# A change to a kernel

A Trainium2 kernel in Tile. Each change is traced through the code before it is run; then its result is given, and at the end why.

## The inputs

From the reference program:

~~~python
D_MODEL = 1024
BATCH = 1
SEQ = 1024
DEPTH = 2
N_EVEN = (DEPTH + 1) // 2
N_ODD = DEPTH // 2
CHUNK = 64
EPS = 1e-6
RET_HEADS = 4
RET_DV = D_MODEL // 2 // RET_HEADS
RET_DK = RET_DV
ROPE_BASE = 10000.0
GLA_HEADS = 4
GLA_DV = D_MODEL // 2 // GLA_HEADS
GLA_DK = GLA_DV // 2
GLA_RANK = 16
GLA_TAU = 16.0
AB_SIZES = (RET_HEADS * RET_DK, RET_HEADS * RET_DK, RET_HEADS * RET_DV, RET_HEADS * RET_DV,
            GLA_HEADS * GLA_DK, GLA_HEADS * GLA_DK, GLA_HEADS * GLA_DV, GLA_HEADS * GLA_DV,
            GLA_RANK)
AB_IN = sum(AB_SIZES)
HGRN_DK = 128
HGRN_HEADS = D_MODEL // HGRN_DK
HGRN_DV = D_MODEL // HGRN_HEADS
C_IN = 4 * D_MODEL
D_FF = ((8 * D_MODEL // 3 + 255) // 256) * 256
N_EXPERTS = 8
TOP_K = 2
EXPERT_FF = 7 * D_MODEL // 2
OUT_SCALE = (2 * DEPTH) ** -0.5
kernel_name = "hybrid_retnet_gla_hgrn2_moe_trunk"
_drawn_inputs = setup_inputs
def setup_inputs(seed: int = 0) -> dict:
    key = jax.random.key(seed)
    ks = jax.random.split(key, 24)
    f32 = jnp.float32
    def nrm(k, shape, scale):
        return jax.random.normal(k, shape, f32) * scale
    def gain(k, shape):
        return 1.0 + 0.02 * jax.random.normal(k, shape, f32)
    ds = D_MODEL ** -0.5
    return {
        "x": nrm(ks[0], (BATCH, SEQ, D_MODEL), 1.0),
        "positions": jnp.broadcast_to(jnp.arange(SEQ, dtype=jnp.int32), (BATCH, SEQ)),
        "norm_mix_g": gain(ks[1], (DEPTH, D_MODEL)),
        "norm_ffn_g": gain(ks[2], (DEPTH, D_MODEL)),
        "final_norm_g": gain(ks[3], (D_MODEL,)),
        "ab_w_in": nrm(ks[4], (N_EVEN, D_MODEL, AB_IN), ds),
        "gla_w_a2": nrm(ks[5], (N_EVEN, GLA_RANK, GLA_HEADS * GLA_DK), GLA_RANK ** -0.5),
        "gla_b_a2": nrm(ks[6], (N_EVEN, GLA_HEADS * GLA_DK), 0.1),
        "ret_norm_g": gain(ks[7], (N_EVEN, RET_DV)),
        "gla_norm_g": gain(ks[8], (N_EVEN, GLA_DV)),
        "ab_w_out": nrm(ks[9], (N_EVEN, D_MODEL, D_MODEL), ds * OUT_SCALE),
        "ffn_w_gate": nrm(ks[10], (N_EVEN, D_MODEL, D_FF), ds),
        "ffn_w_up": nrm(ks[11], (N_EVEN, D_MODEL, D_FF), ds),
        "ffn_w_down": nrm(ks[12], (N_EVEN, D_FF, D_MODEL), D_FF ** -0.5 * OUT_SCALE),
        "hgrn_lb_logits": nrm(ks[13], (DEPTH, HGRN_HEADS * HGRN_DK), 0.1),
        "c_w_in": nrm(ks[14], (N_ODD, D_MODEL, C_IN), ds),
        "hgrn_norm_g": gain(ks[15], (N_ODD, HGRN_DV)),
        "c_w_out": nrm(ks[16], (N_ODD, D_MODEL, D_MODEL), ds * OUT_SCALE),
        "moe_router": nrm(ks[17], (N_ODD, D_MODEL, N_EXPERTS), ds),
        "moe_w_gate": nrm(ks[18], (N_ODD, N_EXPERTS, D_MODEL, EXPERT_FF), ds),
        "moe_w_up": nrm(ks[19], (N_ODD, N_EXPERTS, D_MODEL, EXPERT_FF), ds),
        "moe_w_down": nrm(ks[20], (N_ODD, N_EXPERTS, EXPERT_FF, D_MODEL), EXPERT_FF ** -0.5 * OUT_SCALE),
    }
def setup_inputs(seed=0):
    import zlib
    import numpy as np
    out = dict(_drawn_inputs(seed))
    spreads = {}
    factors = {'norm_mix_g': 2.733,
     'final_norm_g': 8.992,
     'gla_b_a2': 3.401,
     'ret_norm_g': 22.076,
     'gla_norm_g': 22.535,
     'hgrn_lb_logits': 6.533,
     'hgrn_norm_g': 26.876,
     'norm_ffn_g': 8.0}
    for name, (base, spread) in spreads.items():
        noise = np.random.default_rng([zlib.crc32(name.encode()), seed]).standard_normal(out[name].shape)
        drawn = base * np.exp(spread * noise) if base else spread * noise
        out[name] = __import__('jax').numpy.asarray(drawn.astype(out[name].dtype))
    for name, factor in factors.items():
        out[name] = (out[name] * factor).astype(out[name].dtype)
    return out
~~~

## The kernel

This version passes the check below. Parts that the changes do not touch are left out, as marked.

~~~python
import math
from contextlib import ExitStack, contextmanager
import numpy as np
import concourse.bass as bass
import concourse.tile as tile
from concourse import mybir
from concourse.masks import make_identity
F32 = mybir.dt.float32
F32R = mybir.dt.float32r
I32 = mybir.dt.int32
U32 = mybir.dt.uint32
U8 = mybir.dt.uint8
AF = mybir.ActivationFunctionType
OP = mybir.AluOpType
PSUM = bass.MemoryType.PSUM
T = 1024
D = 1024
HT = 512
P = 128
KB = D // P
D_FF = 2816
E_FF = 3584
N_EXP = 8
CAP = 288
TR = 96
CAPS = (256, 288, 284, 280, 272, 264, 256, 256)
BASE = [sum(CAPS[:r]) for r in range(N_EXP + 1)]
N_MAIN = BASE[N_EXP]
MAX_MORE = 3
N_X = 7
N_ROWS = N_MAIN + N_X * CAP
I_MORE = N_EXP * CAP
I_SPARE = I_MORE + N_X * CAP
N_IDX = -(-(I_SPARE + 2 * T) // P) * P
TILES_SEEN = 6
EPS = 1e-6
LEVELS = (1, 2, 4, 8, 16, 32, 64)
BUFS = {"s": 2, "row": 2, "vg": 4, "xr": 3, "hn": 4, "mxl": 2}
C_DEC, C_QDEC, C_KDEC, C_INV, C_BEF, C_MASK = 0, 512, 1024, 1028, 1029, 1157
N_MASK = P + 64 * 7
def shape_constants():
# ... lines 42 to 48 left out
    lg = np.log1p(-np.exp2(-5.0 - np.arange(4, dtype=np.float64)))
    rel = j[None, :] - j[:, None]
    dec = np.where(rel[:, None, :] >= 0, np.exp(np.maximum(rel, 0)[:, None, :] * lg[None, :, None]), 0.0)
    qdec = np.tile(np.exp((j[None, :] + 1.0) * lg[:, None]).reshape(1, -1), (P, 1))
# ... lines 53 to 55 left out
    f32 = np.concatenate([(dec * sc).reshape(P, -1), qdec, kdec * sc,
                          np.tile(inv, 2)[:, None],
# ... lines 58 to 60 left out
class Trunk:
    def __init__(self, tc, ins, consts, scratch, out):
        self.tc, self.nc = tc, tc.nc
        self.i, self.c, self.s, self.out = ins, consts, scratch, out
        self.n = 0
        self.late = []
        self.hold = ()
    def nm(self, base):
        self.n += 1
        return f"{base}{self.n}"
    def pool(self, name, bufs=1, psum=False, **kw):
        kw |= dict(space=PSUM) if psum else {}
        return self.tc.tile_pool(name=self.nm(name), bufs=bufs, reuse_waits="tile", **kw)
    def t(self, pool, shape, tag, bufs=None, dt=F32):
        return pool.tile(shape, dt, name=self.nm(tag), tag=tag, bufs=bufs or BUFS.get(tag))
    def pj(self, shape):
        return self.t(self.pp, shape, "pj")
    def dn(self, shape):
        return self.t(self.pp, shape, "dn")
    def defer(self, ticks, f, *a):
        self.late.append([ticks, f, a])
    def tick(self):
        for e in self.late:
            e[0] -= 1
        go = [e for e in self.late if e[0] <= 0]
        self.late = [e for e in self.late if e[0] > 0]
        with self.tc.issue_after(self.last_mm.ins):
            for _, f, a in go:
                f(*a)
    def flush(self):
        while self.late:
            self.tick()
    def bcast_rows(self, ap, n, parts=P):
        return bass.AP(tensor=ap.tensor, offset=ap.offset, ap=[[0, parts], [1, n]])
    def unit(self, src, pool=None):
        nc = self.nc
        if pool is None:
            pool = self.wps[self.wn % len(self.wps)]
            self.wn += 1
        wp, nst, nhl = pool
        shape = [P, src.shape[1], src.shape[2]]
        st = self.t(wp if nst else self.wps[0][0], shape, "wst", nst or self.wps[0][1])
        nc.sync.dma_start(st, src)
        hi, lo = (self.t(wp, shape, t, nhl, F32R) for t in ("whi", "wlo"))
        with ExitStack() as behind:
            for ins in self.hold:
                behind.enter_context(self.tc.issue_after(ins.ins))
            act = nc.scalar.activation(hi, st, AF.Copy)
            dve = nc.vector.tensor_tensor(lo, st, hi.bitcast(F32), op=OP.subtract)
        self.mark = act, dve
        return hi, lo
    def piece(self, w, c0, n=256, rows=4):
        wv = w.rearrange("(k p) c -> p k c", p=P)
        return [self.unit(wv[:, k:k + rows, c0:c0 + n]) for k in range(0, KB, rows)]
    def mm3(self, ps, l, r, start, stop):
        mm = self.nc.tensor.matmul
        mm(ps, l[0], r[0], start=start, stop=False)
        mm(ps, l[0], r[1], start=False, stop=False)
        self.last_mm = mm(ps, l[1], r[0], start=False, stop=stop)
    def fm(self, pc, banks, xs):
        for u in range(2):
            for b in range(2):
                for n, x in enumerate(xs):
                    for k in range(4):
                        w = [a[:, k, b * P:(b + 1) * P] for a in pc[u]]
                        self.mm3(banks[b][n], w, [a[:, 4 * u + k, :] for a in x],
                                 u == 0 and k == 0, u == 1 and k == 3)
    def tm(self, ps, x, t, pc, order=None):
        rows = KB // len(pc)
        order = order or range(KB)
        for k in order:
            s = slice(t * P, (t + 1) * P)
            self.mm3(ps, [a[:, k, s] for a in x], [a[:, k % rows, :] for a in pc[k // rows]],
                     k == order[0], k == order[-1])
    def rstd(self, ss, n, parts=P):
        nc = self.nc
        r = self.t(self.cp, [P, 4], "rstd", 6)[:parts, :n]
        nc.gpsimd.tensor_scalar(r, ss, 1.0, EPS, op0=OP.mult, op1=OP.add)
        self.last_pow = nc.gpsimd.tensor_tensor(r, r, self.mhalf[:parts, :n], op=OP.pow)
        return r
    def norm_rows(self, pool, tag, h, gain, parts=P):
        nc = self.nc
        hn = self.t(pool, [P, D], tag)[:parts]
        ss = self.t(self.cp, [P, 1], "ss1", 4)[:parts]
        nc.scalar.activation(hn, h, AF.Square, scale=1.0 / 32.0, accum_out=ss)
        r = self.rstd(ss, 1, parts)
        nc.vector.scalar_tensor_tensor(hn, h, r, gain[:parts], op0=OP.mult, op1=OP.mult)
        return hn
    def rows_to_fm(self, ptile, rows, dst, t, blocks=((0, 4, 1.0), (4, 4, 1.0))):
        nc = self.nc
        for b, n, gain in blocks:
            ps = ptile([P, 4, P])[:, :n, :]
            for k in range(n):
                nc.tensor.transpose(ps[:, k, :], rows[:, (b + k) * P:(b + k + 1) * P], self.ident)
            hi, lo = (a[:, b:b + n, t * P:(t + 1) * P] for a in dst)
            nc.scalar.activation(hi, ps, AF.Copy, scale=gain)
            nc.vector.scalar_tensor_tensor(lo, ps, gain, hi.bitcast(F32), op0=OP.mult, op1=OP.subtract)
    def half(self):
        return tuple(self.t(self.hnp, [P, KB, HT], t, 2, F32R) for t in ("xhi", "xlo"))
    def gain_rows(self, pool, tag, ap):
        g = self.t(pool, [P, D], tag)
        self.nc.sync.dma_start(g, self.bcast_rows(ap, D))
        return g
    def build(self, upto=9):
        nc, tc = self.nc, self.tc
        with ExitStack() as ctx:
# ... lines 167 to 170 left out
            self.ident = cp.tile([P, P], F32, name="ident")
            make_identity(nc, self.ident)
            self.mhalf = cp.tile([P, 4], F32, name="mhalf")
            nc.gpsimd.memset(self.mhalf, -0.5)
            with self.pool("hnp") as self.hnp:
# ... lines 176 to 183 left out
                if upto < 3:
                    return
                self.rp = ctx.enter_context(self.pool("route", side="right"))
                with self.mix_pool(1):
                    oT = self.mix_c(x, pc)
# ... lines 189 to 193 left out
    def small_loads(self):
        nc, cp, i = self.nc, self.cp, self.i
        self.hgain = cp.tile([P, 3], F32, name="hgain")
        for n, k in enumerate(("ret_norm_g", "gla_norm_g", "hgrn_norm_g")):
            nc.sync.dma_start(self.hgain[:, n:n + 1], i[k].rearrange("o p -> p o"))
        self.lgt = cp.tile([P, 2, 8], F32, name="lgt")
        nc.sync.dma_start(self.lgt, i["hgrn_lb_logits"].rearrange("l (h p) -> p l h", p=P))
    def lower_bound(self):
        nc, cp, lgt = self.nc, self.cp, self.lgt
        m = cp.tile([P, 8], F32, name="lbm")
        nc.vector.tensor_tensor(m, lgt[:, 0], lgt[:, 1], op=OP.max)
        e = cp.tile([P, 2, 8], F32, name="lbe")
# ... lines 206 to 210 left out
        self.lb = cp.tile([P, 8], F32, name="lb")
        nc.vector.tensor_tensor(self.lb, e[:, 1], m, op=OP.mult)
        self.oml = cp.tile([P, 8], F32, name="oml")
        nc.vector.tensor_scalar(self.oml, self.lb, -1.0, 1.0, op0=OP.mult, op1=OP.add)
        self.omls = cp.tile([P, 8], F32, name="omls")
        nc.vector.tensor_scalar(self.omls, self.oml, P ** -0.5, None, op0=OP.mult)
    @contextmanager
    def mix_pool(self, layer):
        with self.pool("att") as self.ap:
            self.layer = layer
            self.mk = self.ap.tile([P, N_MASK], U8, name=f"mk{layer}")
            self.A = [self.ap.tile([P, 8, P], F32, name=f"A{layer}_{n}", tag=f"A{n}") for n in range(2)]
            yield
    def att_consts(self):
        nc = self.nc
        mf = self.t(self.ap, [P, N_MASK], "row", 1 + self.layer)
        nc.sync.dma_start(mf, self.c["f32"][:, C_MASK:])
        nc.gpsimd.tensor_copy(self.mk, mf)
        for a in self.A:
            nc.gpsimd.memset(a, 0.0)
    def qk(self):
        return self.t(self.ap, [P, T], "qk", (4, 5)[self.layer])
    def qq(self):
        return self.t(self.ap, [P, 2, T + T // 2], "qq", 2 - self.layer)
    def proj_fm(self, w, c0, x, evac):
        pc = self.piece(w, c0)
        banks = [[self.pj([P, HT]) for _ in range(2)] for _ in range(2)]
        self.fm(pc, banks, x)
        evac(banks)
    def proj_tm(self, w, c0, x, dst, func, pc=None):
        pc = pc or self.piece(w, c0)
        for t in range(8):
            ps = self.pj([P, 256])
            self.tm(ps, x[t // 4], t % 4, pc)
            self.nc.scalar.activation(dst[t // 4][:, t % 4, :], ps, func)
    def vg(self):
        return [self.t(self.ap, [P, 4, 256], "vg", 4) for _ in range(2)]
    def ck(self, t, c):
        return t[:, c * P:(c + 1) * P]
    def scores_gated(self, units):
        nc = self.nc
        def rows():
            for u in units:
                for Q, p0, p1, a in u["Q"]:
                    yield u, Q, p0, p1, self.A[a]
        def mask(a, n, shape):
            m = self.mk[:, a:a + n]
            return m[:, None, :].to_broadcast([P] + shape) if len(shape) == 2 else \
                m.rearrange("p (b i) -> p b i", i=shape[2])[:, None, :, :].to_broadcast([P] + shape)
# ... lines 260 to 275 left out
        for n, s in enumerate(LEVELS):
            nb = 64 // s
            M = P - s if s >= 32 else P
# ... lines 279 to 323 left out
    def keys_to_rows(self, src, scale=1.0):
        nc = self.nc
        dst = self.t(self.ap, [P, 8, P], "kt", 1 + self.layer)
        for hb in range(2):
            ps = self.dn([P, 4, P])
            for c in range(4):
                nc.tensor.transpose(ps[:, c, :], self.ck(src, 4 * hb + c), self.ident)
            nc.scalar.activation(dst[:, 4 * hb:4 * hb + 4, :], ps, AF.Copy, scale=scale)
        return dst
    def state(self):
        return self.t(self.ap, [P, 8, P], "s", 2)
    def states(self, KT, V, vc, decay):
        nc = self.nc
        S = self.state()
# ... lines 338 to 347 left out
        return S
    def heads_out(self, heads, V, G, sink):
        nc, ap = self.nc, self.ap
        for hb in range(2):
# ... lines 352 to 370 left out
    def to_dram(self, col):
        od = self.s["o"].rearrange("(t p) d -> p t d", p=P)
        def sink(hb, ost):
            self.nc.gpsimd.dma_start(od[:, 4 * hb:4 * hb + 4, col:col + 256], ost)
        return sink
    def o_halves(self, spans, blocks):
        oT = [self.half(), self.half()]
        for t in range(8):
            o = self.qk()
            for a, b in spans:
                self.nc.sync.dma_start(o[:, a:b], self.s["o"][t * P:(t + 1) * P, a:b])
            self.rows_to_fm(self.dn, o, oT[t // 4], t % 4, blocks)
        return oT
    def to_halves(self, oT, k0, gain):
        nc = self.nc
        def sink(hb, ost):
            for b in range(2):
                ps = self.dn([P, 4, P])
                for t in range(4):
                    nc.tensor.transpose(ps[:, t, :], ost[:, t, b * P:(b + 1) * P], self.ident)
                hi, lo = (a[:, k0 + b, :].rearrange("p (t i) -> p t i", t=4) for a in oT[hb])
                nc.scalar.activation(hi, ps, AF.Copy, scale=gain)
                nc.vector.scalar_tensor_tensor(lo, ps, gain, hi.bitcast(F32), op0=OP.mult, op1=OP.subtract)
        return sink
    def ab_consts(self):
        nc, ap, cp = self.nc, self.ap, self.cp
        cst = ap.tile([P, C_INV + 1], F32, name="rcst")
        nc.sync.dma_start(cst, self.c["f32"][:, :C_INV + 1])
        wa2 = cp.tile([16, 256], F32, name="wa2")
        nc.sync.dma_start(wa2, self.i["gla_w_a2"][0])
        ba2 = cp.tile([P, 2], F32, name="ba2")
        nc.sync.dma_start(ba2, self.i["gla_b_a2"].rearrange("o (b p) -> p (o b)", p=P))
        return cst, wa2, ba2
    def mix_ab(self, x):
# ... lines 405 to 415 left out
        G = self.vg()
        bt = ap.tile([P, 8, 16], F32, name="bt")
# ... lines 418 to 441 left out
        def ev_q(banks):
            for b in range(2):
                for hf in range(2):
                    for a in range(2):
                        r = slice(64 * a, 64 * a + 64)
                        nc.vector.tensor_copy(qs[b][r, a, hf * HT:(hf + 1) * HT], banks[b][hf][r])
        def ev_k(banks):
            for b in range(2):
                for hf in range(2):
                    nc.scalar.activation(ks[b][:, hf * HT:(hf + 1) * HT], banks[b][hf], AF.Copy, scale=64 ** -0.5)
# ... lines 452 to 474 left out
        for pr in (1, 0):
            u = dict(QQ=qs[pr], Q=[(qs[pr][:, a], 64 * a, 64 * a + 64, a) for a in range(2)],
                     K=ks[pr], f=fs[pr], T=self.t(ap, [P, HT], "tt", 2))
            self.scores_gated([u])
            V = self.vg()
            self.proj_tm(w, 2560 + 256 * pr, x, V, AF.Copy)
            if pr == 0:
                G = self.vg()
                self.proj_tm(w, 3072, x, G, AF.Silu)
            KT = self.keys_to_rows(ks[pr])
            S = self.state()
# ... lines 486 to 499 left out
        for pr in range(2):
            Q, K = self.qq(), [self.qk() for _ in range(2)]
            Q = [Q[:, a, :T] for a in range(2)]
            for base, dst in ((0, Q), (512, K)):
                def ev(X, dst=dst):
                    for hf in range(2):
                        s = slice(hf * HT, (hf + 1) * HT)
                        for b in range(2):
                            t = self.t(ap, [P, HT], "t2", 2)
                            nc.vector.tensor_tensor(dst[b][:, s], X[b][hf], cos[:, s], op=OP.mult)
                            for a in range(2):
                                i, o = slice(64 * a, 64 * a + 64), slice(64 - 64 * a, 128 - 64 * a)
                                nc.vector.tensor_tensor(t[o], X[b][hf][i], sin[i, s], op=OP.mult)
                            nc.gpsimd.tensor_tensor(dst[b][:, s], dst[b][:, s], t, op=OP.add)
# ... lines 514 to 525 left out
            V, G = self.vg(), self.vg()
            self.proj_tm(w, 1024 + 256 * pr, x, V, AF.Copy)
            heads = []
            for a in range(2):
                hd = 2 * pr + a
                KT = self.keys_to_rows(K[a], kdec[:, hd:hd + 1])
                S = self.states(KT, V, slice(P * a, P * a + P), lambda c, hd=hd: self.c["cdec"][hd])
# ... lines 533 to 581 left out
    def mix_c(self, x, pc):
# ... lines 583 to 585 left out
        for pr in range(4):
            def vgp(which, pc=None):
                t = self.vg()
                self.proj_tm(w, (2048, 3072)[which] + 256 * pr, x, t, (AF.Copy, AF.Silu)[which], pc)
                return t
            if pr == 0:
                V = vgp(0, pc)
                self.att_consts()
                G = vgp(1)
            QQ = self.qq()
            us = [dict(QQ=QQ[:, a:a + 1], Q=[(QQ[:, a], 0, P, a)], K=self.qk(), f=self.qk(),
                       T=self.t(ap, [P, HT], "tt", 2)) for a in range(2)]
            def ev_q(banks):
                for b in range(2):
                    for hf in range(2):
                        nc.scalar.activation(QQ[:, b, hf * HT:(hf + 1) * HT], banks[b][hf], AF.Silu)
            def ev_f(banks):
                for b in range(2):
                    h = 2 * pr + b
                    for hf in range(2):
                        f, k = (us[b][n][:, hf * HT:(hf + 1) * HT] for n in ("f", "K"))
                        nc.scalar.activation(f, banks[b][hf], AF.Sigmoid)
                        nc.scalar.activation(k, banks[b][hf], AF.Sigmoid, scale=-1.0)
                        nc.vector.tensor_scalar(f, f, self.oml[:, h:h + 1], self.lb[:, h:h + 1],
                                                op0=OP.mult, op1=OP.add)
                        nc.vector.tensor_scalar(k, k, self.omls[:, h:h + 1], None, op0=OP.mult)
# ... lines 612 to 614 left out
            if pr:
                V = vgp(0)
            heads = []
            for a in range(2):
                u = us[a]
                S = self.states(self.keys_to_rows(u["K"]), V, slice(P * a, P * a + P),
                                lambda c, u=u: u["t"][:, c:c + 1])
                heads.append((self.A[a], lambda c, u=u, S=S: [(self.ck(u["Q"][0][0], c), S[:, c, :])]))
            if pr:
                G = vgp(1)
# ... lines 625 to 629 left out
    def outproj(self, w, src, oT, w2, pairs, done):
        nc = self.nc
        wv = w.rearrange("(k p) c -> p k c", p=P)
        wu = [[None] * 4 for _ in range(2)]
        for i, k in enumerate(pairs):
            for n in range(2):
                wu[n][k] = self.unit(wv[:, 2 * k:2 * k + 2, n * HT:(n + 1) * HT], self.wps[0] if i < 2 else w2)
        order = [2 * k + b for k in pairs for b in range(2)]
        for t in range(8):
            h = self.t(self.op, [P, D], "h", 6)
            nc.sync.dma_start(h, src[t * P:(t + 1) * P, :])
            for n in range(2):
                ps = self.pj([P, HT])
                self.tm(ps, oT[t // 4], t % 4, wu[n], order)
                hc = h[:, n * HT:(n + 1) * HT]
                nc.vector.tensor_tensor(hc, hc, ps, op=OP.add)
            self.tick()
            self.defer(1, done, h, t)
    def outproj_ab(self, oT, w2):
        nc = self.nc
        g = self.gain_rows(self.op, "gain", self.i["norm_ffn_g"][0])
        x = [None, None]
        def place(hn, t):
            if t % 4 == 0:
                x[t // 4] = self.half()
            self.rows_to_fm(self.dn, hn, x[t // 4], t % 4)
        def done(h, t):
            nc.gpsimd.dma_start(self.s["h0"][t * P:(t + 1) * P, :], h)
            hn = self.norm_rows(self.op, "hn", h, g)
            self.defer(max(1, 4 * (t // 4) + 3 - t), place, hn, t)
        self.outproj(self.i["ab_w_out"][0], self.i["x"][0], oT, w2, (0, 2, 3, 1), done)
        self.flush()
        return x
    def outproj_c(self, oT, w2):
        nc = self.nc
        g = self.gain_rows(self.op, "gain", self.i["norm_ffn_g"][1])
        with self.tc.issue_after(self.last_pow.ins), self.tc.issue_after(self.mark[1].ins):
            self.router_setup()
        def done(h, t):
            nc.gpsimd.dma_start(self.s["h2"][t * P:(t + 1) * P, :], h)
            hn = self.norm_rows(self.op, "hn", h, g)
            nc.gpsimd.dma_start(self.s["hn2"][t * P:(t + 1) * P, :], hn)
            self.route(hn, t)
        self.outproj(self.i["c_w_out"][0], self.s["h1"], oT, w2, (0, 1, 2, 3), done)
        self.flush()
        self.route_end()
    def ffn(self, x):
        nc, i = self.nc, self.i
        wg, wu, wd = (i[k][0] for k in ("ffn_w_gate", "ffn_w_up", "ffn_w_down"))
        wd = wd.rearrange("(f p) c -> p f c", p=P)
        NF2 = D_FF // 256
        with self.pool("ffn") as fp:
            g = self.gain_rows(fp, "gain", i["norm_mix_g"][1])
            def finish(h, dst, t):
                hn = self.norm_rows(fp, "hn", h, g)
                self.rows_to_fm(self.dn, hn, dst, t)
            for hf in range(2):
                hid = []
# ... lines 688 to 701 left out
                for u in range(4):
# ... lines 703 to 705 left out
                    hs.append(h)
                acc = [(self.dn if n > 3 else self.pj)([P, HT]) for n in range(8)]
                for f2 in range(NF2):
                    hh, hl = (self.t(fp, [P, 2, HT], t, 2, F32R) for t in ("hh", "hl"))
                    nc.scalar.activation(hh, hid[f2], AF.Copy)
                    nc.vector.tensor_tensor(hl, hid[f2], hh.bitcast(F32), op=OP.subtract)
                    for b in range(2):
                        f = 2 * f2 + b
                        wt = self.unit(wd[:, f:f + 1, :])
                        for u in range(4):
                            for n in range(2):
                                self.mm3(acc[2 * u + n], [a[:, b, u * P:(u + 1) * P] for a in (hh, hl)],
                                         [a[:, 0, n * HT:(n + 1) * HT] for a in wt], f == 0, f == 2 * NF2 - 1)
                    self.tick()
                if hf:
                    pc = self.piece(i["c_w_in"][0], 2048)
                for u in range(4):
                    r0 = hf * HT + u * P
                    for n in range(2):
                        hc = hs[u][:, n * HT:(n + 1) * HT]
                        nc.vector.tensor_tensor(hc, hc, acc[2 * u + n], op=OP.add)
                    nc.gpsimd.dma_start(self.s["h1"][r0:r0 + P, :], hs[u])
                    self.defer(1 + u, finish, hs[u], x[hf], u)
            self.flush()
        return pc
    def router_setup(self):
        nc, cp = self.nc, self.rp
        r = self.r = {}
        r["w"] = cp.tile([P, KB, N_EXP], F32, name="wr")
        nc.gpsimd.dma_start(r["w"], self.i["moe_router"][0].rearrange("(k p) e -> p k e", p=P))
        r["before"] = cp.tile([P, P], F32, name="before")
        nc.gpsimd.dma_start(r["before"], self.c["f32"][:, C_BEF:C_BEF + P])
        r["ones"] = cp.tile([P, P], F32, name="ones")
        nc.vector.memset(r["ones"], 1.0)
        self.iota8 = cp.tile([P, N_EXP], F32, name="iota8")
        nc.gpsimd.iota(self.iota8, pattern=[[1, N_EXP]], base=0, channel_multiplier=0,
                       allow_small_or_imprecise_dtypes=True)
        self.tok = cp.tile([P, 8], I32, name="tok")
        nc.gpsimd.iota(self.tok, pattern=[[P, 8]], base=0, channel_multiplier=1)
        self.spare = cp.tile([P, 8, 2], F32, name="spare")
        nc.gpsimd.iota(self.spare, pattern=[[P, 8], [T, 2]], base=I_SPARE, channel_multiplier=1,
                       allow_small_or_imprecise_dtypes=True)
        r["cum"] = cp.tile([P, N_EXP], F32, name="cum")
        nc.vector.memset(r["cum"], 0.0)
        self.rows = cp.tile([P, 8, 2], I32, name="rows")
        self.pick = cp.tile([P, 3, 8, 2], F32, name="pick")
        z = cp.tile([P, N_IDX // P], I32, name="zidx")
        nc.gpsimd.memset(z, 0)
        nc.gpsimd.dma_start(self.s["idx"].rearrange("(p n) o -> p (n o)", p=P), z)
        self.scat = []
    def route(self, hn, t):
        nc, tc, r, cp = self.nc, self.tc, self.r, self.rp
        hT = self.t(self.op, [P, KB, P], "kt", 2)
        for b in range(2):
            ps = self.dn([P, 4, P])
            for k in range(4):
                nc.tensor.transpose(ps[:, k, :], hn[:, (4 * b + k) * P:(4 * b + k + 1) * P], self.ident)
            if b:
                nc.scalar.activation(hT[:, 4 * b:4 * b + 4, :], ps, AF.Copy)
            else:
                nc.vector.tensor_copy(hT[:, 4 * b:4 * b + 4, :], ps)
        ps = self.dn([P, 2, N_EXP])
        for k in range(KB):
            nc.tensor.matmul(ps[:, 0, :], hT[:, k, :], r["w"][:, k, :], start=k == 0, stop=k == KB - 1)
        if t == TILES_SEEN:
            self.first_expert()
        s = self.t(cp, [P, 80], "rs", 2)
        lg, mx, oh1, oh2, oh, pos, jk = (s[:, 8 * n:8 * n + 8] for n in range(7))
        sp, ov = (s[:, 64 + 2 * n:66 + 2 * n] for n in range(2))
        top, ef, pp = (self.pick[:, n, t, :] for n in range(3))
        ix = self.t(cp, [P, 8], "rix", 2, U32)
        nc.vector.tensor_copy(lg, ps[:, 0, :])
        nc.vector.max(mx, lg)
        nc.vector.max_index(ix, mx, lg)
        nc.vector.tensor_copy(top, mx[:, 0:2])
        nc.vector.tensor_copy(ef, ix[:, 0:2])
        nc.vector.tensor_scalar(oh1, self.iota8, ef[:, 0:1], None, op0=OP.is_equal)
        nc.vector.tensor_scalar(oh2, self.iota8, ef[:, 1:2], None, op0=OP.is_equal)
        nc.vector.tensor_tensor(oh, oh1, oh2, op=OP.add)
        nc.tensor.matmul(ps[:, 1, :], r["before"], oh, start=True, stop=False)
        nc.tensor.matmul(ps[:, 1, :], r["ones"], r["cum"], start=False, stop=True)
        nc.vector.tensor_copy(pos, ps[:, 1, :])
        nc.vector.tensor_tensor(r["cum"], r["cum"], oh, op=OP.add)
        for n, o in enumerate((oh1, oh2)):
            nc.vector.scalar_tensor_tensor(jk, o, 1.0, pos, op0=OP.mult, op1=OP.mult, accum_out=pp[:, n:n + 1])
        nc.vector.scalar_tensor_tensor(sp, ef, float(CAP), pp, op0=OP.mult, op1=OP.add)
        nc.vector.tensor_scalar(ov, pp, float(CAP), None, op0=OP.is_ge)
        self.where(self.rows[:, t, :], ov, self.spare[:, t, :], sp)
        for n in range(2):
            st = nc.gpsimd.indirect_dma_start(
                out=self.s["idx"], out_offset=bass.IndirectOffsetOnAxis(ap=self.rows[:, t, n:n + 1], axis=0),
                in_=self.tok[:, t:t + 1], in_offset=None)
            self.unordered(st, self.scat, "every pick has its own row")
    def unordered(self, ins, others, why):
        for o in others:
            self.tc.declare_no_dep(ins.ins, o.ins, reason=why)
        others.append(ins)
    def where(self, out, cond, a, b):
        nc = self.nc
        w = self.t(self.rp, [P] + list(b.shape)[1:], f"wh{len(b.shape)}", 2)[:b.shape[0]]
        nc.vector.tensor_tensor(w, a, b, op=OP.subtract)
        nc.vector.tensor_tensor(w, w, cond, op=OP.mult)
        return nc.vector.tensor_tensor(out, w, b, op=OP.add)
    def first_expert(self):
        nc, cp, r = self.nc, self.rp, self.r
        ps = self.dn([P, N_EXP])
        nc.tensor.matmul(ps, r["ones"], r["cum"], start=True, stop=True)
        s = cp.tile([P, 3, N_EXP], F32, name="few")
        key, mx, self.head = (s[:, n, :] for n in range(3))
        ix = cp.tile([P, N_EXP], U32, name="fewix")
        nc.vector.scalar_tensor_tensor(key, ps, -8.0, self.iota8, op0=OP.mult, op1=OP.subtract)
        nc.vector.max(mx, key)
        nc.vector.max_index(ix, mx, key)
        self.order1 = cp.tile([1, 1], I32, name="order1")
        nc.vector.tensor_copy(self.order1, ix[0:1, 0:1])
        nc.vector.tensor_copy(key[:, 0:1], ix[:, 0:1])
        nc.vector.tensor_scalar(self.head, self.iota8, key[:, 0:1], HEAD, op0=OP.is_equal, op1=OP.mult)
        self.e1 = self.load_index(self.order1)
    def load_index(self, ap):
        return self.nc.values_load(ap, engines={mybir.EngineType.SP}, min_val=0, max_val=N_EXP - 1,
                                   skip_runtime_bounds_check_because=WHY)
    def rank(self):
        nc, cp, r = self.nc, self.rp, self.r
        ps = self.dn([P, N_EXP])
        nc.tensor.matmul(ps, r["ones"], r["cum"], start=True, stop=True)
        s = cp.tile([P, 7, N_EXP], F32, name="rank")
        key, srt, order, xt, run, one, th = (s[:, n, :] for n in range(7))
        self.srt, self.order, self.xt, self.run, self.one = srt, order, xt, run, one
        nc.vector.scalar_tensor_tensor(key, ps, 8.0, self.iota8, op0=OP.mult, op1=OP.subtract)
        nc.vector.tensor_tensor(key, key, self.head, op=OP.add)
        nc.vector.max(srt, key)
        ix = cp.tile([P, N_EXP], U32, name="rankix")
        nc.vector.max_index(ix, srt, key)
        nc.vector.tensor_copy(order, ix)
        self.ordn = cp.tile([1, N_EXP], I32, name="ordn")
        nc.vector.tensor_copy(self.ordn, ix[0:1, :])
        nc.vector.tensor_scalar(srt[:, 0:1], srt[:, 0:1], HEAD, None, op0=OP.subtract)
        q = cp.tile([P, 4, 16], F32, name="q")
# ... lines 844 to 858 left out
        self.over = cp.tile([P, 16], F32, name="over")
        nc.vector.tensor_tensor(self.over, pos, ca, op=OP.subtract)
        self.ov = cp.tile([P, 16], F32, name="ov")
# ... lines 862 to 865 left out
        eg = cp.tile([P, 8, 4], F32, name="eg")
# ... lines 867 to 877 left out
        self.xn = cp.tile([1, N_EXP], I32, name="xn")
        nc.vector.tensor_copy(self.xn, run[0:1, :])
    def route_end(self):
        nc, cp, r = self.nc, self.rp, self.r
        self.gate = cp.tile([P, 8, 2], F32, name="gate")
        e = cp.tile([P, 8, 3], F32, name="ge")
        for n in range(2):
            nc.vector.tensor_tensor(e[:, :, n], self.pick[:, 0, :, n], self.pick[:, 0, :, 0], op=OP.subtract)
        nc.scalar.activation(e[:, :, 0:2], e[:, :, 0:2], AF.Exp)
        nc.vector.tensor_tensor(e[:, :, 2], e[:, :, 0], e[:, :, 1], op=OP.add)
        nc.vector.reciprocal(e[:, :, 2], e[:, :, 2])
        for n in range(2):
            nc.vector.tensor_tensor(self.gate[:, :, n], e[:, :, n], e[:, :, 2], op=OP.mult)
        self.rowf = cp.tile([P, 8, 2], F32, name="rowf")
    def expert_weights(self, e):
        return [self.i[k][0, bass.ds(e, 1)].rearrange("o a b -> (o a) b")
                for k in ("moe_w_gate", "moe_w_up", "moe_w_down")]
    @contextmanager
    def expert_pool(self):
        with self.pool("mx") as self.mp, self.pool("w2") as w2:
            wps = self.wps
            self.wps = [wps[0], wps[0], (w2, 2, 2)]
            yield
            self.wps = wps
# ... lines 902 to 925 left out
    def whole_expert(self, idx0, row0, cap, e):
        w = self.expert_weights(e)
        x = self.tokens(idx0, cap)
        self.down(self.gate_up(x, w), w, self.store_rows(row0), now=True)
    def tokens(self, idx0, cap):
# ... lines 931 to 933 left out
        cuts = [(a, min(tr, cap - a)) for a in range(0, cap, tr)]
# ... lines 935 to 937 left out
        ixs = []
        for j, (a, n) in enumerate(cuts):
            ixs.append((a, n, ix[:n, j:j + 1]))
            xr = self.t(mp, [P, D], "xr", 3)[:n, :]
            nc.gpsimd.indirect_dma_start(out=xr, out_offset=None, in_=self.s["hn2"],
                                         in_offset=bass.IndirectOffsetOnAxis(ap=ix[:n, j:j + 1], axis=0))
            for b in range(2):
                ps = self.pj([P, 4, P])[:, :, :n]
                for k in range(4):
                    nc.tensor.transpose(ps[:, k, :], xr[:, (4 * b + k) * P:(4 * b + k + 1) * P], self.ident[:n, :n])
                hi = xh[:, 4 * b:4 * b + 4, a:a + n]
                nc.scalar.activation(hi, ps, AF.Copy)
                nc.vector.tensor_tensor(xl[:, 4 * b:4 * b + 4, a:a + n], ps, hi.bitcast(F32), op=OP.subtract)
        return xh, xl, ixs
    def gate_up(self, x, w):
        nc, mp = self.nc, self.mp
        NF = E_FF // P
# ... lines 955 to 972 left out
    def down(self, hid, w, sink, now=False):
        nc, mp = self.nc, self.mp
        NF = E_FF // P
        cap = hid[0].shape[2]
        cuts = [c[:2] for c in hid[2]]
        wd = w[2].rearrange("(f p) c -> p f c", p=P)
        if len(cuts) <= 2:
            for ch in range(2):
                acc = [self.dn([P, HT])[:n] for _, n in cuts]
                for fg in range(NF // 2):
                    wt = self.unit(wd[:, 2 * fg:2 * fg + 2, ch * HT:(ch + 1) * HT])
                    for b in range(2):
                        f = 2 * fg + b
                        for j, (a, n) in enumerate(cuts):
                            self.mm3(acc[j], [x[:, f, a:a + n] for x in hid[:2]], [x[:, b, :] for x in wt],
                                     f == 0, f == NF - 1)
                    self.tick()
                for j, (a, n) in enumerate(cuts):
                    if now and ch:
                        sink(ch, j, a, n, acc[j])
                    else:
                        self.defer(3, sink, ch, j, a, n, acc[j])
            if now:
                self.flush()
            return
        def rows(ch, yT):
            for j, (a, n) in enumerate(cuts):
                ps = self.pj([P, 4, P])[:n]
                for d in range(4):
                    nc.tensor.transpose(ps[:, d, :], yT[:, d, a:a + n], self.ident)
                sink(ch, j, a, n, ps.rearrange("p d c -> p (d c)"))
        copies = ()
        for ch in range(2):
            acc = [self.dn([P, CAP])[:, :cap] for _ in range(4)]
            for fg in range(NF // 2):
                self.hold = copies if fg else ()
                wt = self.unit(wd[:, 2 * fg:2 * fg + 2, ch * HT:(ch + 1) * HT])
                self.hold = ()
                for b in range(2):
                    f = 2 * fg + b
                    for d in range(4):
                        self.mm3(acc[d], [a[:, b, d * P:(d + 1) * P] for a in wt], [a[:, f, :] for a in hid[:2]],
                                 f == 0, f == NF - 1)
                self.tick()
            yT = self.t(mp, [P, 4, CAP], "yT", 2)[:, :, :cap]
            copies = [nc.scalar.activation(yT[:, d, :], acc[d], AF.Copy) if d % 2 else
                      nc.vector.tensor_copy(yT[:, d, :], acc[d]) for d in range(4)]
            if now and ch:
                rows(ch, yT)
            else:
                self.defer(2, rows, ch, yT)
        if now:
            self.flush()
    def store_rows(self, row0):
        def sink(ch, j, a, n, ps):
            nc = self.nc
            y = self.t(self.mp, [P, HT], "y", 3)[:n, :]
            nc.scalar.activation(y, ps, AF.Copy)
            nc.gpsimd.dma_start(self.s["ys"][bass.ds(row0 + a, n), ch * HT:(ch + 1) * HT], y)
        return sink
    def precombine_later(self, bound):
        nc, mp, cp = self.nc, self.mp, self.rp
        self.fgain = self.gain_rows(mp, "gain", self.i["final_norm_g"])
        rf = self.rowf
        m, gm = (cp.tile([P, 8, 2], F32, name=n) for n in ("rowm", "gatem"))
        rc = cp.tile([P, 8, 2], I32, name="rowc")
# ... lines 1039 to 1041 left out
        def load(t):
            a = self.t(mp, [P, KB * CAP], "mxh", 2)
            b = self.t(mp, [P, KB * CAP], "mxl", 2)
            h, ys, o = a[:, :D], (a[:, D:2 * D], b[:, :D]), b[:, D:2 * D]
            nc.sync.dma_start(h, self.s["h2"][t * P:(t + 1) * P, :])
            for n in range(2):
                nc.gpsimd.indirect_dma_start(out=ys[n], out_offset=None, in_=self.s["ys"][:bound, :],
                                             in_offset=bass.IndirectOffsetOnAxis(ap=rc[:, t, n:n + 1], axis=0))
            self.defer(1 if t < 5 else 5, add, t, h, ys, o)
        def add(t, h, ys, o):
            act, dve = self.mark
            with self.tc.issue_after(dve.ins), self.tc.issue_after(act.ins):
                for n in range(2):
                    nc.vector.scalar_tensor_tensor(h, ys[n], gm[:, t, n:n + 1], h, op0=OP.mult, op1=OP.add)
                nc.gpsimd.dma_start(self.s["acc"][t * P:(t + 1) * P, :], h)
                ss = self.t(cp, [P, 1], "ss1", 4)
                nc.scalar.activation(o, h, AF.Square, scale=1.0 / 32.0, accum_out=ss)
                nc.vector.scalar_tensor_tensor(o, h, self.rstd(ss, 1), self.fgain, op0=OP.mult, op1=OP.mult)
            nc.gpsimd.dma_start(self.out[0, t * P:(t + 1) * P, :], o)
        for t, n in enumerate((3, 5, 7, 9, 11, 13, 18, 25)):
            self.defer(n, load, t)
    def last_rows(self, ixs, e):
        nc, mp, cp = self.nc, self.mp, self.rp
        acc, gs, dst, sums, done = [], [], [], [], []
        out = self.out[0]
        slot = cp.tile([P, 3], F32, name="slot")
        nc.gpsimd.iota(slot, pattern=[[8 * ixs[0][1], 3]], base=0, channel_multiplier=8,
                       allow_small_or_imprecise_dtypes=True)
        def add(ch, j, n, ps):
            a = acc[j][:, ch * HT:(ch + 1) * HT]
            o = self.t(mp, [P, HT], "y", 3)[:n, :]
            nc.vector.scalar_tensor_tensor(a, ps, gs[j], a, op0=OP.mult, op1=OP.add)
            nc.scalar.activation(o, a, AF.Square, scale=1.0 / 32.0, accum_out=sums[j][:, ch:ch + 1])
            return a
        def sink(ch, j, _, rows, ps):
            gain = self.fgain[:rows, ch * HT:(ch + 1) * HT]
            if ch == 0:
                a = self.t(mp, [P, D], "xr", 3)[:rows, :]
                off = bass.IndirectOffsetOnAxis(ap=ixs[j][2], axis=0)
                nc.gpsimd.indirect_dma_start(out=a, out_offset=None, in_=self.s["acc"], in_offset=off)
                eg = self.t(cp, [P, 4], "egr", 3)[:rows, :]
                nc.gpsimd.indirect_dma_start(out=eg, out_offset=None, in_=self.s["eg"], in_offset=off)
                g = self.t(cp, [P, 4], "gr", 3)[:rows, :]
                for n in range(2):
                    nc.vector.scalar_tensor_tensor(g[:, n:n + 1], eg[:, n:n + 1], float(e), eg[:, 2 + n:3 + n],
                                                   op0=OP.is_equal, op1=OP.mult)
                nc.vector.tensor_tensor(g[:, 2:3], g[:, 0:1], g[:, 1:2], op=OP.add)
                nc.vector.tensor_tensor(g[:, 3:4], slot[:rows, j:j + 1], self.srt[:rows, e:e + 1], op=OP.is_ge)
                d = self.t(cp, [P, 1], "dst", 3, I32)[:rows, :]
                nc.vector.tensor_copy(g[:, 0:1], ixs[j][2])
                nc.vector.scalar_tensor_tensor(d, g[:, 3:4], 4.0 * T, g[:, 0:1], op0=OP.mult, op1=OP.add)
                acc.append(a)
                gs.append(g[:, 2:3])
                dst.append(d)
                sums.append(self.t(cp, [P, 3], "sums", 3)[:rows, :])
                a = add(ch, j, rows, ps)
                nc.vector.tensor_tensor(a, a, gain, op=OP.mult)
                return
            a = add(ch, j, rows, ps)
            ss = sums[j]
            nc.gpsimd.tensor_tensor(ss[:, 2:3], ss[:, 0:1], ss[:, 1:2], op=OP.add)
            r = self.rstd(ss[:, 2:3], 1, rows)
            nc.scalar.activation(acc[j][:, :HT], acc[j][:, :HT], AF.Copy, scale=r)
            nc.vector.scalar_tensor_tensor(a, a, r, gain, op0=OP.mult, op1=OP.mult)
            st = nc.gpsimd.indirect_dma_start(
                out=out, out_offset=bass.IndirectOffsetOnAxis(ap=dst[j][:, :1], axis=0), in_=acc[j], in_offset=None,
                bounds_check=T - 1, oob_is_err=False)
            self.unordered(st, done, "a token has one row in an expert")
        return sink
    def further_tiles(self, nx):
# ... lines 1112 to 1115 left out
        with self.pool("ft") as fp:
            base = fp.tile([P, N_EXP], F32, name="xbase")
            nc.vector.tensor_tensor(base, self.run, self.xt, op=OP.subtract)
            rowx, w = (fp.tile([P, 16], F32, name=n) for n in ("rowx", "xw"))
# ... lines 1120 to 1128 left out
            dst = fp.tile([P, 16], I32, name="xdst")
# ... lines 1130 to 1137 left out
            z = fp.tile([P, HT], F32, name="zrow")
# ... lines 1139 to 1143 left out
            s = fp.tile([1, 3, N_EXP], F32, name="xef")
# ... lines 1145 to 1152 left out
            xe = fp.tile([1, 8], I32, name="xe")
# ... lines 1154 to 1173 left out
WHY = "made on the chip from counts of at most 1024 tokens"
HEAD = 65536.0
SCRATCH = {"o": ([T, D], F32), "h0": ([T, D], F32), "h1": ([T, D], F32), "h2": ([T, D], F32), "hn2": ([T, D], F32),
           "acc": ([T, D], F32), "eg": ([T, 4], F32), "idx": ([N_IDX, 1], I32), "ys": ([N_ROWS, D], F32)}
_INS = ['x', 'positions', 'norm_mix_g', 'norm_ffn_g', 'final_norm_g', 'ab_w_in', 'gla_w_a2', 'gla_b_a2', 'ret_norm_g',
        'gla_norm_g', 'ab_w_out', 'ffn_w_gate', 'ffn_w_up', 'ffn_w_down', 'hgrn_lb_logits', 'c_w_in', 'hgrn_norm_g',
        'c_w_out', 'moe_router', 'moe_w_gate', 'moe_w_up', 'moe_w_down']
def kernel(**inputs):
# ... lines 1182 to 1186 left out
    for name, a in [(n, np.ascontiguousarray(inputs[n])) for n in _INS] + [("f32c", f32c)]:
        arrays[f"in_{name}_dram"] = a
        ins[name] = nc.dram_tensor(f"in_{name}_dram", a.shape, mybir.dt.from_np(a.dtype), kind="ExternalInput").ap()
    scratch = {n: nc.dram_tensor(f"scr_{n}", s, d, kind="Internal").ap() for n, (s, d) in SCRATCH.items()}
    out = nc.dram_tensor("out_0_dram", [1, T, D], F32, kind="ExternalOutput").ap()
# ... lines 1192 to 1196 left out
~~~

## The check

Each version is built for the chip and then run in the instruction-level simulator with its race detector on. The run must end, and the outputs must be finite and agree with the reference within bounds. A version can fail by a data race, a semaphore race, a deadlock, NaN or inf, wrong values, a read of memory that it has not written, or a refusal by the build. The simulator fills memory that was never written with NaN and refuses most reads of bytes that still belong to an earlier tile. Tile gives a tile its slot at its first write; tiles of one tag take their slots in the order in which the code first writes them, while other ready work may be reordered; a deadlock over slots is found when the kernel is built.

## Change 1, to the kernel above

~~~diff
--- before.py
+++ after.py
@@ -136,6 +136,7 @@
         nc = self.nc
         r = self.t(self.cp, [P, 4], "rstd", 6)[:parts, :n]
         nc.gpsimd.tensor_scalar(r, ss, 1.0, EPS, op0=OP.mult, op1=OP.add)
+        self.last_rstd = r
         self.last_pow = nc.gpsimd.tensor_tensor(r, r, self.mhalf[:parts, :n], op=OP.pow)
         return r
     def norm_rows(self, pool, tag, h, gain, parts=P):
@@ -667,9 +668,10 @@
             self.router_setup()
         def done(h, t):
             nc.gpsimd.dma_start(self.s["h2"][t * P:(t + 1) * P, :], h)
+            ps = self.logits(h)
             hn = self.norm_rows(self.op, "hn", h, g)
             nc.gpsimd.dma_start(self.s["hn2"][t * P:(t + 1) * P, :], hn)
-            self.route(hn, t)
+            self.route(ps, self.last_rstd, t)
         self.outproj(self.i["c_w_out"][0], self.s["h1"], oT, w2, (0, 1, 2, 3), done)
         self.flush()
         self.route_end()
@@ -733,6 +735,9 @@
         r = self.r = {}
         r["w"] = cp.tile([P, KB, N_EXP], F32, name="wr")
         nc.gpsimd.dma_start(r["w"], self.i["moe_router"][0].rearrange("(k p) e -> p k e", p=P))
+        gain = cp.tile([P, KB], F32, name="wrg")
+        nc.gpsimd.dma_start(gain, self.i["norm_ffn_g"][1].rearrange("(k p) -> p k", p=P))
+        nc.gpsimd.tensor_tensor(r["w"], r["w"], gain[:, :, None].to_broadcast([P, KB, N_EXP]), op=OP.mult)
         r["before"] = cp.tile([P, P], F32, name="before")
         nc.gpsimd.dma_start(r["before"], self.c["f32"][:, C_BEF:C_BEF + P])
         r["ones"] = cp.tile([P, P], F32, name="ones")
@@ -753,13 +758,13 @@
         nc.gpsimd.memset(z, 0)
         nc.gpsimd.dma_start(self.s["idx"].rearrange("(p n) o -> p (n o)", p=P), z)
         self.scat = []
-    def route(self, hn, t):
-        nc, tc, r, cp = self.nc, self.tc, self.r, self.rp
+    def logits(self, h):
+        nc, r = self.nc, self.r
         hT = self.t(self.op, [P, KB, P], "kt", 2)
         for b in range(2):
             ps = self.dn([P, 4, P])
             for k in range(4):
-                nc.tensor.transpose(ps[:, k, :], hn[:, (4 * b + k) * P:(4 * b + k + 1) * P], self.ident)
+                nc.tensor.transpose(ps[:, k, :], h[:, (4 * b + k) * P:(4 * b + k + 1) * P], self.ident)
             if b:
                 nc.scalar.activation(hT[:, 4 * b:4 * b + 4, :], ps, AF.Copy)
             else:
@@ -767,6 +772,9 @@
         ps = self.dn([P, 2, N_EXP])
         for k in range(KB):
             nc.tensor.matmul(ps[:, 0, :], hT[:, k, :], r["w"][:, k, :], start=k == 0, stop=k == KB - 1)
+        return ps
+    def route(self, ps, rstd, t):
+        nc, tc, r, cp = self.nc, self.tc, self.r, self.rp
         if t == TILES_SEEN:
             self.first_expert()
         s = self.t(cp, [P, 80], "rs", 2)
@@ -774,7 +782,7 @@
         sp, ov = (s[:, 64 + 2 * n:66 + 2 * n] for n in range(2))
         top, ef, pp = (self.pick[:, n, t, :] for n in range(3))
         ix = self.t(cp, [P, 8], "rix", 2, U32)
-        nc.vector.tensor_copy(lg, ps[:, 0, :])
+        nc.vector.tensor_scalar(lg, ps[:, 0, :], rstd, None, op0=OP.mult)
         nc.vector.max(mx, lg)
         nc.vector.max_index(ix, mx, lg)
         nc.vector.tensor_copy(top, mx[:, 0:2])
@@ -991,7 +999,7 @@
                     if now and ch:
                         sink(ch, j, a, n, acc[j])
                     else:
-                        self.defer(3, sink, ch, j, a, n, acc[j])
+                        self.defer(3 if now else 1, sink, ch, j, a, n, acc[j])
             if now:
                 self.flush()
             return
@@ -1058,7 +1066,7 @@
                 nc.scalar.activation(o, h, AF.Square, scale=1.0 / 32.0, accum_out=ss)
                 nc.vector.scalar_tensor_tensor(o, h, self.rstd(ss, 1), self.fgain, op0=OP.mult, op1=OP.mult)
             nc.gpsimd.dma_start(self.out[0, t * P:(t + 1) * P, :], o)
-        for t, n in enumerate((3, 5, 7, 9, 11, 13, 18, 25)):
+        for t, n in enumerate((3, 5, 7, 9, 11, 13, 18, 23)):
             self.defer(n, load, t)
     def last_rows(self, ixs, e):
         nc, mp, cp = self.nc, self.mp, self.rp
~~~

### Trace

1. The hunks, in order.
   - `rstd`: stores the AP `r` (tag "rstd", 6 slots, pool `cp`) as `self.last_rstd`.
   - `outproj_c.done`: calls `self.logits(h)` before `norm_rows`; `route` takes `ps` and `self.last_rstd`.
   - `router_setup`: new tile "wrg" [128, 8] F32 in `rp`, one GpSimd-queue DMA, one in-place GpSimd `tensor_tensor` on `r["w"]`.
   - `route` is split: `logits` keeps the "kt" tile, three "dn" tiles, the transposes of `h`, and the eight matmuls.
   - `route`: the copy `lg <- ps[:, 0, :]` becomes `tensor_scalar` with `rstd`.
   - `down`, two-cut branch: sink delay 3 becomes 1 when not `now`.
   - `precombine_later`: last load tick 25 becomes 23.

2. Algebra. Before, `hn = h * r * gain` and logits = sum over d of `hn[d] * w[d]`. After, `w` is scaled by `gain` and the sum is multiplied by `r`, which is one number per token. The two are equal up to fp32 rounding. Is the index right? `r["w"]` uses "(k p) e -> p k e" and the new tile "(k p) -> p k" with the same p=128, so element [p, k] is feature 128k+p in both. The gain row is `norm_ffn_g[1]`, the row that `g` loads in `outproj_c`. It agrees.

3. Could rounding change a choice of experts? Router weights have scale 1/32, normed rows have gain near 8, so logits are of order 8. An fp32 rounding difference is around 1e-5 or below. For 1024 tokens with gaps of order one between second and third logit, the expected number of flips is about 0.01. The gates come from `pick[:, 0]`, which copies `mx` after the scaling, so the softmax sees true logits. This stays a small residual risk.

4. Is `last_rstd` the right value when read? `self.last_rstd = r` is set before the pow, but it is an AP, not a value. The pow `nc.gpsimd.tensor_tensor(r, r, ...)` is traced before `norm_rows` returns, and the new reader is traced after it, so Tile records the dependency on the pow. Inside `done`, `norm_rows` is the only call of `rstd` between the two, and no tick runs there. For t=0, t=3 and t=7 the pair is therefore of the same tile. The seventh following `rstd` would be needed to return to the slot, and its write waits for the reader.

5. Does any step alter `h` before or after `logits(h)`? `norm_rows` writes `hn` and `ss`, and only reads `h`. The last writer of `h` is `nc.vector.tensor_tensor(hc, hc, ps, op=OP.add)` for n=1, before `self.defer(1, done, h, t)`. `done` runs one tick later and still reads tile t, and a tile's release depends on all its accessors, so tile t is still held. The tensor is complete at the transposes.

6. PSUM in `logits` and `route`. The order of "dn" first writes is: transpose bank b=0, bank b=1, logits bank, then at t=6 the one in `first_expert`. Before, it was the same order. What stands between the logits matmuls and their reader now is `norm_rows` and two DMAs, none of which asks for "dn". A wait circle through the norm would need the norm to wait for `ps` or for its reader; it reads `h` and the gain row, not `ps`. No deadlock closes here.

7. The second group in that bank: `matmul(ps[:, 1, :], r["before"], oh, start=True, stop=False)`. Its start clears written-bits over the whole bank, but not data, as the Trainium skill's PSUM page states. The logits group has ended and `lg` is read before `oh` exists, so the columns of `ps[:, 0, :]` are complete and consumed.

8. Operands of the new read: `tensor_scalar(lg, ps[:, 0, :], rstd, None, op0=OP.mult)` on VectorE. One tensor input from PSUM, a [128, 1] fp32 pointer scalar from SBUF, output in SBUF. The PSUM page limits VectorE to one tensor input from PSUM and does not count pointer scalars. All start at partition 0, so nothing mixes quadrants. Legal.

9. The new GpSimd instruction: inputs `r["w"]` [128, 8, 8] and `gain[:, :, None].to_broadcast(...)`, both SBUF, partition dim 0 stepping one row, last dim step 0 on a read. GpSimd may do this; no PSUM operand is present. Both inputs are written by DMAs traced just above, and the matmuls that read `r["w"]` come later, so Tile orders DMA, multiply and matmul. In place, each output element has its own input element, so order inside the instruction is harmless.

10. The gain DMA has 4-byte runs: 128 × 8 = 1024 elements. The router load beside it has 128 × 8 runs of 32 bytes, also 1024 descriptors, so the descriptor count equals one already carried by that queue. Growth in `rp` is 32 bytes per partition; the total cannot be formed from the printed lines, and the growth is small. Both new GpSimd-queue instructions fall under `issue_after(self.last_pow.ins)`, whose instruction is traced before `router_setup` is called and is earlier in order.

11. Sink delay. Two-cut `down` makes 28 / 2 = 14 ticks per `ch`. Not `now`: ch=0 sinks used to fire at tick 17 of the call, now at tick 15; ch=1 sinks fire one tick after the call's last. Could a sink read an unfinished accumulator? It is traced after the matmul with `stop`, so the read waits. It releases "dn" earlier, which only eases slots: ch=1 takes its two accumulators before that tick, as before. Sinks of ch=0 still precede those of ch=1, so `acc[j]`, `gs[j]` and `sums[j]` exist when ch=1 indexes them.

12. Does the earlier ch=0 sink in `last_rows` gather `s["acc"]` before all adds are traced? Tile 7: load at 25, `defer(5, add)`, so add at 30 before; now 23 and 28. If the last expert is called without `now`, its first sink moves by 2 as well, so the distance to the final add is the same. If it is called with `now`, the sink keeps 3 and the distance grows by 2. Where `precombine_later` is called and the ticks of `gate_up` are left out (`moe`, `gate_up`); the relation does not need the absolute counts, provided both run on the same tick count.

13. Earlier load 7 and the slots "mxh"/"mxl" (2 each). Load 5 at 13, its add at 18; load 6 at 18, its add at 23; load 7 at 23. In tick 23 the list holds load 7 first (queued at the start), then add 6 (queued at tick 18). Load 7 would take the slot of tile 5, whose last readers were traced at tick 18, so it does not wait on add 6. Tick 18 has the same shape: load 6 precedes add 5 and takes the other slot, whose last readers were traced before tick 18. No cycle, as far as these loads go.

14. Do the gathers of `s["ys"]` stay behind the stores? For a two-cut expert just before, the `store_rows` sinks come at tick 1 instead of 3, while load 0 is at 3. Stores move earlier in the trace, never later, so the gather finds them written. The "y" tag of 3 slots is written and read within each sink, which allows reuse.

15. Weighing. No fault was found. The riskiest access is the last expert's gather of `s["acc"]`; the shift of load 7 from 25 to 23 does not move add 7 behind it. Next is the read of `last_rstd`, closed by the pow traced inside `norm_rows`. Residual risk lies in left-out tick counts and routing ties. The forecast is a pass.

Verdict before the run: it passes the check (chance of passing: 88 in 100).

### Result

The version passed the check.

## Why change 1 passed

A near version produced NaN or inf:

~~~text
NonfiniteError: scr_ys has 13824 nan elements, 10.546875% of the runs that the gather moves
~~~

From that version to this one (the hunks that bear on the fault; 8 others are left out):

~~~diff
--- before.py
+++ after.py
@@ -992,5 +1000,5 @@
                         sink(ch, j, a, n, acc[j])
                     else:
-                        self.defer(9, sink, ch, j, a, n, acc[j])
+                        self.defer(3 if now else 1, sink, ch, j, a, n, acc[j])
             if now:
                 self.flush()
~~~

The tightest place is the two-cut branch of `down`: its stores into `s["ys"]` must be traced before the gathers in `precombine_later` that read those rows. Tile draws dependencies in the order in which the code issues accesses, so a gather traced first gets no wait on a later store. The line that keeps this right is `self.defer(3 if now else 1, sink, ch, j, a, n, acc[j])`: without `now`, the `ch` = 1 sinks fire on the next tick, while load 0 is deferred by 3.

The near version had `self.defer(9, ...)`. Its message fits that line: 13824 / 0.10546875 = 131072 = 128 × 1024, one gather of a tile, and 13824 = 27 × 512, so likely 27 rows lacking one `ch` half. The `ch` = 0 sinks fire inside the 14 ticks of `ch` = 1, even at 9; the `ch` = 1 sinks come 9 ticks after the call's last, behind load 0 if `precombine_later` follows that `down` directly (`moe` is left out). The message names the buffer, not the pair. The kernel before the change used 3; a sink queued earlier runs first on an equal tick, which protects it under the same call order.

On a chip. No chip run of this version is shown, and a pass in the simulator leaves that open.

The trace in hindsight. Step 14 decided it: stores at 1 instead of 3, load 0 at 3. It rests on the left-out `moe` for the call order, and step 15 ranked the `s["acc"]` gather as riskiest instead.

Step 4 is false at "The seventh following `rstd`": with 6 slots the sixth following one returns to the slot. Step 6 is false at "`norm_rows` and two DMAs": only the `hn2` store stands there, because the `h2` store precedes `ps = self.logits(h)`; at t=6 `first_expert` comes before the reader as well.

Steps 12 and 13 rest partly on left-out lines; step 3's flip count is a guess. For the inputs run, the pass settles the doubts about ties and `s["acc"]` in the simulator; the doubt about slots is settled when the kernel is built.

To carry over. When a change alters the tick delay of deferred stores to DRAM, count the ticks, and the list order on equal ticks, so that each store is still traced before every deferred gather of the same rows.
